# A change to a kernel

A Trainium2 kernel in Tile for eight cores. Each change is traced through the code before it is run; then its result is given, and at the end why.

## The inputs

From the reference program:

~~~python
D_MODEL = 1024
BATCH = 1
SEQ = 256
DEPTH = 2
GRID_W = 64
CTX_LEN = 256
RMS_EPS = 1e-6
N_MOD = 9
D_FF = 2816
POOL_WINDOWS = (2, 4, 8, 16)
POOL_GROUPS = len(POOL_WINDOWS)
POOL_DIM = D_MODEL // 2
POOL_GROUP_DIM = POOL_DIM // POOL_GROUPS
MLA_HEADS = D_MODEL // 128
QK_NOPE_DIM = 64
QK_ROPE_DIM = 32
QK_HEAD_DIM = QK_NOPE_DIM + QK_ROPE_DIM
V_HEAD_DIM = 64
Q_LORA_RANK = 768
KV_LORA_RANK = 256
ROPE_AXIS_DIM = QK_ROPE_DIM // 2
ROPE_THETA = 10000.0
ATTN_SCALE = 1.0 / math.sqrt(QK_HEAD_DIM)
QBLOCK = 128
AB_IN_DIM = POOL_DIM + Q_LORA_RANK + KV_LORA_RANK + QK_ROPE_DIM
AB_OUT_DIM = POOL_DIM + MLA_HEADS * V_HEAD_DIM
CONV_DIM = D_MODEL
CONV_WIDTH = 3
N_EVEN = (DEPTH + 1) // 2
N_ODD = DEPTH // 2
kernel_name = 'hybrid_pool_mla_shortconv_dit_block'
_drawn_inputs = setup_float32
def setup_float32(seed: int = 0) -> dict:
    key = jax.random.key(0)
    ks = jax.random.split(key, 24)
    def nrm(k, shape, scale):
        return jax.random.normal(k, shape, jnp.float32) * scale
    D, F = D_MODEL, D_FF
    return {
        'x': nrm(ks[0], (BATCH, SEQ, D), 1.0),
        'c': nrm(ks[1], (BATCH, D), 1.0),
        'ctx': nrm(ks[2], (BATCH, CTX_LEN, D), 1.0),
        'c_ctx': nrm(ks[3], (D,), 1.0),
        'norm_g': 1.0 + nrm(ks[4], (DEPTH, 3, D), 0.02),
        'w_mod': nrm(ks[5], (DEPTH, D, N_MOD * D), 0.5 * D ** -0.5),
        'b_mod': nrm(ks[6], (DEPTH, N_MOD * D), 0.02),
        'ffn_w_gate': nrm(ks[7], (DEPTH, 2, D, F), D ** -0.5),
        'ffn_w_up': nrm(ks[8], (DEPTH, 2, D, F), D ** -0.5),
        'ffn_w_down': nrm(ks[9], (DEPTH, 2, F, D), F ** -0.5),
        'ab_w_in': nrm(ks[10], (N_EVEN, D, AB_IN_DIM), D ** -0.5),
        'pool_w': nrm(ks[11], (N_EVEN, POOL_GROUPS, POOL_GROUP_DIM, POOL_GROUP_DIM), POOL_GROUP_DIM ** -0.5),
        'pool_scale': 1.0 + nrm(ks[12], (N_EVEN, POOL_DIM), 0.1),
        'q_norm_g': 1.0 + nrm(ks[13], (N_EVEN, Q_LORA_RANK), 0.02),
        'w_uq': nrm(ks[14], (N_EVEN, Q_LORA_RANK, MLA_HEADS * QK_HEAD_DIM), Q_LORA_RANK ** -0.5),
        'kv_norm_g': 1.0 + nrm(ks[15], (N_EVEN, KV_LORA_RANK), 0.02),
        'w_ukv': nrm(ks[16], (N_EVEN, KV_LORA_RANK, MLA_HEADS * (QK_NOPE_DIM + V_HEAD_DIM)), KV_LORA_RANK ** -0.5),
        'ab_w_out': nrm(ks[17], (N_EVEN, AB_OUT_DIM, D), AB_OUT_DIM ** -0.5),
        'conv_w_in': nrm(ks[18], (N_ODD, D, 3 * CONV_DIM), D ** -0.5),
        'conv_w': nrm(ks[19], (N_ODD, CONV_WIDTH, CONV_DIM), CONV_WIDTH ** -0.5),
        'conv_w_out': nrm(ks[20], (N_ODD, CONV_DIM, D), CONV_DIM ** -0.5),
        'final_norm_g': 1.0 + nrm(ks[21], (D,), 0.02),
    }
def setup_float32(seed=0):
    import zlib
    import numpy as np
    out = dict(_drawn_inputs(seed))
    spreads = {}
    factors = {'ctx': 4.654,
     'norm_g': 3.898,
     'q_norm_g': 8.0,
     'w_uq': 2.669,
     'kv_norm_g': 8.0,
     'final_norm_g': 2.765}
    for name, (base, spread) in spreads.items():
        noise = np.random.default_rng([zlib.crc32(name.encode()), seed]).standard_normal(out[name].shape)
        drawn = base * np.exp(spread * noise) if base else spread * noise
        out[name] = __import__('jax').numpy.asarray(drawn.astype(out[name].dtype))
    for name, factor in factors.items():
        out[name] = (out[name] * factor).astype(out[name].dtype)
    return out
def setup_inputs():
    return {k: jnp.asarray(v).astype(jnp.bfloat16) for k, v in setup_float32(0).items()}
~~~

## The kernel

This version passes the check below. Parts that the changes do not touch are left out, as marked.

~~~python
import math
import numpy as np
import ml_dtypes
from concourse import mybir
import concourse.bass as bass
BF = mybir.dt.bfloat16
FH = mybir.dt.float16
F32 = mybir.dt.float32
I32 = mybir.dt.int32
AF = mybir.ActivationFunctionType
ALU = mybir.AluOpType
AX = mybir.AxisListType
GROUPS = [list(range(8))]
ALL = ("core_a", "core_b", "hbm")
EPS = 1e-6
SCALE = 1.0 / math.sqrt(96.0)
FB = 2
W1, W2, WM = 16, 8, 12
T = 16
def input_shard_spec():
    return {
        "x": (None, ALL, None),
# ... lines 23 to 36 left out
def _perm():
    return np.array([32 * R + 16 * h + t for h in range(2) for R in range(8) for t in range(T)])
def _rope():
    tok = np.arange(256)
    f = np.power(np.float32(10000.0), -np.arange(0, 16, 2, dtype=np.float32) / np.float32(16))
    ar = (tok // 64)[:, None].astype(np.float32) * f
    ac = (tok % 64)[:, None].astype(np.float32) * f
    cos = np.concatenate([np.cos(ar), np.cos(ar), np.cos(ac), np.cos(ac)], 1)
    sin = np.concatenate([np.sin(ar), np.sin(ar), np.sin(ac), np.sin(ac)], 1)
    return cos.astype(np.float32), sin.astype(np.float32)
# ... lines 47 to 58 left out
    return np.repeat(out, 2, axis=0).reshape(8, 2, 128, 256).transpose(0, 2, 1, 3).astype(ml_dtypes.bfloat16)
def kernel(tc, ins, outs):
    E = mybir.EngineType
    with tc.manual_schedule(engines={E.PE, E.DVE, E.Activation, E.Pool, E.SP}):
        _body(tc, ins, outs)
def _body(tc, ins, outs):
    nc = tc.nc
    out = outs[0]
    P = 128
# ... lines 68 to 71 left out
    two = np.tile(np.eye(32), (2, 2))
    sel_d = nc.inline_tensor(np.concatenate([np.tile(np.eye(T), (8, 1)), np.concatenate([two, 0 * two], 0)], 1).astype(bf), name="c_sel")
# ... lines 74 to 76 left out
    tabs_d = nc.inline_tensor(np.ascontiguousarray(np.concatenate([qt, kt], 1)), name="c_tabs")
    hi = float(np.float32(EPS).astype(bf))
    with tc.sbuf_pool(name="sb", bufs=1) as sb, tc.psum_pool(name="ps", bufs=1) as pp:
        V, A, TE, G = nc.vector, nc.scalar, nc.tensor, nc.gpsimd
        def tile(shape, dt, name):
            return sb.tile(list(shape), dt, name=name)
        def rot(shape, dt, name, bufs=2):
            return sb.tile(list(shape), dt, name=name, tag=name, bufs=bufs)
        def ptile(shape, dt, tag):
            return pp.tile(list(shape), dt, name="ps_" + tag, tag=tag, bufs=2 if tag in "gu" else 1)
        def after(dma, ins_):
            tc.add_manual_dep(dma.ins, ins_.ins.name, mybir.DependencyInfo(mybir.DependencyClass.Sync, mybir.DependencyReason.DATA), reason="pace")
        shared = []
        def rtile(shape, dt, name):
            t = tile(shape, dt, name)
            shared.append(t)
            return t
        NMOD = (32, 64, 24, 24, 24, 24)
        r_mod = [rtile([P, 8, n], F32, f"r_mod{i}") for i, n in enumerate(NMOD)]
        NU, NR = 14, 14
        r_u = [rtile([P, 8, 8, T], FH, f"r_u{i}") for i in range(NU)]
        r_p = [[rtile([P, 512], FH, f"r_p{i}_{n}") for n in range(2)] for i in range(NR)]
        r_zq = [rtile([96, 8, P], FH, f"r_zq{h}") for h in range(2)]
        r_kv = [rtile([P, 8, 3, n * T], FH, f"r_kv{n}{i}") for i, n in ((0, 2), (1, 1), (2, 1))]
        r_ss = rtile([P, 8, 2], F32, "r_ss")
        r_fin = [rtile([P, 1024], BF, f"r_fin{h}") for h in range(2)]
        nsem = 6 + NU + 2 * NR + 2 + 3 + 1 + 2
        junk = tile([P, 256], BF, "junk")
        V.memset(junk[:, 0:1], 0.0)
        epsl = tile([2, 2 * P], BF, "epsl")
        V.memset(epsl[:, 0:P], EPS - hi)
        V.memset(epsl[0:1, 0:P], hi)
        V.memset(epsl[:, P:2 * P], 1.0)
# ... lines 110 to 117 left out
        A.dma_start(out=cc2[:, 1:2], in_=ins["c_ctx"][:].rearrange("(p o) -> p o", o=1))
# ... lines 119 to 122 left out
        def load_mod(w, l, k, c0, c1, step=1024):
            for c in range(c0, c1, step):
                nc.sync.dma_start(out=w[:, c:c + step], in_=ins["w_mod"][l, :, k * 3072 + c:k * 3072 + c + step])
        ident = tile([P, P], BF, "ident")
        A.activation(out=junk[:, 1:2], in_=junk[:, 0:1], func=AF.Silu)
        A.dma_start(out=ident[:], in_=ident_d[:, :])
        load_mod(wm0[0], 0, 0, 0, 2048)
# ... lines 130 to 134 left out
        A.activation(out=scf[:], in_=cc2[:], func=AF.Silu)
        sel = tile([P, 80], BF, "sel")
        def load_ffn(l, i, dd=512, pairs=""):
            wg = rot([P, 8, 352], BF, "wg", FB)
            wu = rot([P, 8, 352], BF, "wu", FB)
            wd = rot([P, 3, 1024], BF, "wd", FB)
            def gen():
                for w, src in ((wg, "ffn_w_gate"), (wu, "ffn_w_up")):
                    name = "gu"[w is wu]
                    cuts = [(q, 2) for q in range(0, 8, 2)] if name in pairs else [(q, 1) for q in range(8)]
                    if name == "u" and pairs == "U":
                        cuts = ((0, 2), (2, 2), (4, 1), (5, 1), (6, 1), (7, 1))
                    for q, kk in cuts:
                        yield nc.sync.dma_start(out=w[:, q:q + kk, :],
                                                in_=ins[src][l, i, q * P:(q + kk) * P, :].rearrange("(k p) f -> p k f", p=P))
                for c in range(0, 1024, dd):
                    for j in range(3):
                        m = P if j < 2 else 96
                        yield nc.sync.dma_start(out=wd[0:m, j, c:c + dd], in_=ins["ffn_w_down"][l, i, j * P:j * P + m, c:c + dd])
            return (wg, wu, wd), gen()
# ... lines 155 to 163 left out
        w_kv = tile([P, 8, 288], BF, "w_kv")
# ... lines 165 to 167 left out
        wukv = tile([P, 2, 128], BF, "wukv")
# ... lines 169 to 197 left out
        with tc.collective(replica_groups=GROUPS, shared_outs=[t[:] for t in shared], sems=nsem) as cc:
            sems = iter(cc.sems)
            def gather(dst, src, pattern, **sizes):
                s = next(sems)
                inc = cc.remote_dma_broadcast_einops(dst, src, remote_sem=s, repeat=pattern, sizes=sizes)
                cc.wait_inc(s, inc, acquire=[dst])
            def scatter(dst, src, pattern, **sizes):
                s = next(sems)
                inc = cc.remote_dma_broadcast_einops(dst, src, remote_sem=s, rearrange=pattern, sizes=sizes)
                cc.wait_inc(s, inc, acquire=[dst])
            iu, ip = iter(r_u), iter(r_p)
            FC = ((0, 128), (1, 128), (2, 96))
            t3 = lambda ap: ap.rearrange("p (r t) -> p r t", t=T)
            def bc8(ap, n=T):
                return ap.unsqueeze(2).to_broadcast([P, 8, n])
# ... lines 213 to 216 left out
            msend = [tile([P, n], F32, f"modsend{i}") for i, n in enumerate(NMOD)]
            def mod_mm(idx, w, at, cols, j0, j1, tag="u", defer=False):
                n = (j1 - j0) * cols
                pm = ptile([P, 2 * n], F32, tag)
                for j in range(j0, j1):
                    o = 2 * cols * (j - j0)
                    TE.matmul(pm[:, o:o + 2 * cols], w[:, j * P:(j + 1) * P], scv[:, 0:2 * cols], start=True, stop=True)
                f = lambda: V.tensor_reduce(out=msend[idx][:, at // 2:at // 2 + n], in_=pm[:].rearrange("p (n w) -> p n w", w=2), axis=AX.X, op=ALU.add)
                return f if defer else f()
            def mod_send(idx):
                gather(r_mod[idx][:], msend[idx][:], "R p f -> S p R f")
            def mod_sum(idx):
                md = tile([P, NMOD[idx]], F32, f"modsum{idx}")
                V.tensor_reduce(out=md[:], in_=r_mod[idx][:].rearrange("p r f -> p f r"), axis=AX.X, op=ALU.add)
                return md
            bT, last = {}, {}
            SH, GS, GT = {}, {}, {}
            def ss_coef(key, l, k, m):
                mb = tile([P, 16], F32, "mb" + "%d%d%s" % key)
                V.tensor_tensor(out=mb[:], in0=m, in1=bT[l][:, k * 24:k * 24 + 16], op=ALU.add)
                gs = tile([P, 8], F32, "gs" + "%d%d%s" % key)
                V.scalar_tensor_tensor(out=gs[:], in0=mb[:, 8:16], scalar=1.0, in1=ng(l, k), op0=ALU.add, op1=ALU.mult)
                GS[key], SH[key] = gs[:], mb[:, 0:8]
            def gate_coef(key, l, k, m, mul):
                g2 = tile([P, 8], F32, "gt" + "%d%d%s" % key)
                V.tensor_tensor(out=g2[:], in0=m, in1=bT[l][:, k * 24 + 16:k * 24 + 24], op=ALU.add)
                if mul != 1.0:
                    V.tensor_scalar(out=g2[:], in0=g2[:], scalar1=mul, scalar2=None, op0=ALU.mult)
                GT[key] = g2[:]
            def rsqrt(x, shape, fill=()):
                n = shape[1]
                fill = iter(fill)
# ... lines 249 to 260 left out
            def square(h):
                sq = rot([P, 8, T], BF, "sq", 4)
                V.tensor_tensor(out=sq[:], in0=h[:], in1=h[:], op=ALU.mult)
                return sq
            def mean_sq(sq):
                pms = ptile([P, T], F32, "st")
                TE.matmul(pms[:], epsl[:, 0:P], epsl[:, P:P + T], start=True, stop=False)
                for c in range(8):
                    TE.matmul(pms[:], ones[:], sq[:, c, :], start=False, stop=(c == 7))
                return pms
            def mean_sq2(sq):
                pms = ptile([P, 2 * T], F32, "st")
                TE.matmul(pms[:], epsl[:, 0:P], epsl[:, P:P + 2 * T], start=True, stop=False)
                for c in range(8):
                    TE.matmul(pms[:], ones[:], sq[:, c, :, :].rearrange("p a t -> p (a t)"), start=False, stop=(c == 7))
                return pms[:, 0:T], pms[:, T:2 * T]
            def stats(h):
                return mean_sq(square(h))
            def rs_b(rs):
                return rs[:].unsqueeze(1).to_broadcast([P, 8, T])
            def scaled(h, key):
                hg = rot([P, 8, T], F32, "hn", 4)
                V.tensor_tensor(out=hg[:], in0=h[:], in1=bc8(GS[key]), op=ALU.mult)
                return hg
            def norm_tail(*jobs, mid=None):
                last["own"] = []
                normed(*((hg[:], hg, pms) for hg, pms, key in jobs), mid=mid)
                out = []
                for hg, pms, key in jobs:
                    us = rot([P, 8, T], FH, "us", 4)
                    V.tensor_tensor(out=us[:], in0=hg[:], in1=bc8(SH[key]), op=ALU.add)
                    last["own"].append(us)
                    out.append(send_u(us))
                return out if len(jobs) > 1 else out[0]
            def norm_own(hg, pms, key):
                normed((hg[:], hg, pms))
                us = rot([P, 8, T], FH, "uo", 2)
                V.tensor_tensor(out=us[:], in0=hg[:], in1=bc8(SH[key]), op=ALU.add)
                return us
            def normed(*jobs, mid=None):
# ... lines 301 to 312 left out
                for i, (out, hg, pms) in enumerate(jobs):
                    V.scalar_tensor_tensor(out=out, in0=rs_b(q[i]), scalar=2.2825189, in1=hg[:], op0=ALU.add, op1=ALU.mult)
            def send_u(us):
                d = next(iu)
                gather(d[:].rearrange("p r c t -> p r (c t)"), us[:].rearrange("p c t -> p (c t)"), "R p f -> S p R f")
                return d
            def sum_up(d):
                y = ptile([P, 8, T], F32, "y")
                for c in range(8):
                    TE.matmul(y[:, c, :], d[c // 4][:, (c % 4) * P:(c % 4 + 1) * P], sel[:, 0:T], start=True, stop=True)
                return y
            def update(h, d, gkey):
                y = sum_up(d)
                tmp = rot([P, 8, T], F32, "tmp")
                V.tensor_tensor(out=tmp[:], in0=y[:], in1=bc8(GT[gkey]), op=ALU.mult)
                V.tensor_tensor(out=h[:], in0=h[:], in1=tmp[:], op=ALU.add)
            def down(pairs, n, tag="o"):
                po = ptile([P, 512], F32, "o%d" % n if tag == "o" else tag)
                for i, (a, b) in enumerate(pairs):
                    TE.matmul(po[:], a, b[:, n * 512:(n + 1) * 512], start=(i == 0), stop=(i == len(pairs) - 1))
                return po
            def push(po, n, d, eng):
                pt = rot([P, 512], FH, "part%d" % n)
                i = (A.copy if eng is A else V.tensor_copy)(out=pt[:], in_=po[:])
                scatter(d[n][:], pt[:], "R (S t) f -> S (R t) f", t=T)
                last["push"] = i
            class Half:
                def __init__(self, u, w, tag="y"):
                    self.tag = tag
                    self.u, (self.wg, self.wu, self.wd) = u, w
                    self.sg = rot([P, 3, P], F32, "sg")
                    self.hh = rot([P, 3, P], FH, "hh")
                def mm(self, ps, w, ch, m):
                    for k in range(8):
                        TE.matmul(t3(ps), w[:, k, ch * P:ch * P + m], self.u[:, :, k, :], start=(k == 0), stop=(k == 7))
                def g(self, a=0, b=3):
                    if a == 0:
                        self.pg = ptile([P, 3, P], F32, "g")
                    for ch, m in FC[a:b]:
                        self.mm(self.pg[0:m, ch, :], self.wg, ch, m)
                    if b == 3:
                        A.activation(out=self.sg[:, 0:2, :], in_=self.pg[:, 0:2, :], func=AF.Silu)
                        A.activation(out=self.sg[0:96, 2, :], in_=self.pg[0:96, 2, :], func=AF.Silu)
                def up(self):
                    self.up_mm(0)
                    self.up_mm(1)
                    self.up_hh()
                    self.up_mm(2)
                def up_mm(self, ch):
                    if ch == 0:
                        self.pu = ptile([P, 2, P], F32, "u")
                    if ch < 2:
                        self.mm(self.pu[:, ch, :], self.wu, ch, P)
                        return
                    pv = ptile([96, P], F32, self.tag)
                    self.mm(pv[:], self.wu, 2, 96)
                    V.scalar_tensor_tensor(out=self.hh[0:96, 2, :], in0=pv[:], scalar=1.0 / 16, in1=self.sg[0:96, 2, :],
                                           op0=ALU.mult, op1=ALU.mult)
                def up_hh(self):
                    V.scalar_tensor_tensor(out=self.hh[:, 0:2, :], in0=self.pu[:], scalar=1.0 / 16, in1=self.sg[:, 0:2, :],
                                           op0=ALU.mult, op1=ALU.mult)
                def down(self, d):
                    for n in range(2):
                        push(down([(self.hh[0:m, ch, :], self.wd[0:m, ch, :]) for ch, m in FC], n), n, d, A)
                def down_both(self, d):
                    po = [ptile([P, 512], F32, "o%d" % n) for n in range(2)]
                    for n, ch in ((0, 0), (0, 1), (1, 0), (0, 2), (1, 1), (1, 2)):
                        m = FC[ch][1]
                        TE.matmul(po[n][:], self.hh[0:m, ch, :], self.wd[0:m, ch, n * 512:(n + 1) * 512], start=(ch == 0), stop=(ch == 2))
                        if ch == 2:
                            push(po[n], n, d, A)
            def warm(n, tag="g", w=P):
                d = ptile([P, 512], F32, tag)
                for _ in range(n):
                    TE.matmul(d[:, 0:w], ones[:], warmer[:, 0:w], start=True, stop=True)
# ... lines 388 to 405 left out
            def mod0(j0, j1):
                for j in range(j0, j1):
                    TE.matmul(pm[:].rearrange("p a b c -> p (a b c)")[:, 4 * j:4 * j + 4], wm0[0][:, j * P:(j + 1) * P], scv[:, 0:4], start=True, stop=True)
            mod0(0, 8)
            st4 = ptile([P, 64], F32, "st")
# ... lines 411 to 430 left out
            def sum0(s, si):
                V.tensor_reduce(out=m0[s][:], in_=r_mod[0][:].rearrange("p r (f a) -> p a f r", a=2)[:, si], axis=AX.X, op=ALU.add)
# ... lines 433 to 450 left out
            H = {n: Half(u0[n], w_a0, "o1") for n, s in order}
# ... lines 452 to 463 left out
            wkr = tile([P, 8, 96], BF, "wkr")
            for b in range(2):
                o = 256 + 16 * b
                G.tensor_scalar(out=wkr[:, :, 16 * b:16 * b + 8], in0=w_kv[:, :, o + 8:o + 16], scalar1=-1.0, scalar2=None, op0=ALU.mult)
                G.tensor_copy(out=wkr[:, :, 16 * b + 8:16 * b + 16], in_=w_kv[:, :, o:o + 8])
                G.tensor_copy(out=wkr[:, :, 32 + 32 * b:64 + 32 * b], in_=w_kv[:, :, 256:288])
            H["gA"].up()
            H["gA"].down(rp["gA"])
            md1 = mod_sum(1)
            m1v = md1[:].rearrange("p (a b) -> p a b", b=2)
            def coefs1(s, si):
                gate_coef((0, 0, s), 0, 0, m1v[:, 0:8, si], 8.0)
                ss_coef((0, 1, s), 0, 1, m1v[:, 8:24, si])
            coefs1("h", 0)
            tabB = tile([P, 96], F32, "tabB")
            pt = ptile([P, 96], BF, "st")
            TE.transpose(pt[:], sB[:], ident[0:96, 0:96])
            V.tensor_copy(out=tabB[:], in_=pt[:])
            bT[1] = tabB[:, 0:72]
            kvg, gq = tabB[:, 80:82], tabB[0:96, 72:80]
            wq = tile([96, 8, P], FH, "wq")
            for k in range(8):
                A.activation(out=wq[:, k, 0:96], in_=wuq[:, k, :], func=AF.Copy, scale=gq[:, k:k + 1])
            for b in range(2):
                o = 64 + 16 * b
                G.tensor_scalar(out=wq[:, :, 96 + 16 * b:104 + 16 * b], in0=wq[:, :, o + 8:o + 16], scalar1=-1.0, scalar2=None, op0=ALU.mult)
                G.tensor_copy(out=wq[:, :, 104 + 16 * b:112 + 16 * b], in_=wq[:, :, o:o + 8])
            wk3 = tile([P, 3, P], FH, "wk3")
            G.memset(wk3[:], 0.0)
            G.tensor_copy(out=wk3[64:128, 2, 64:128], in_=identh[64:128, 64:128])
            wv = tile([P, 2, 64], FH, "wv")
            for k in range(2):
                A.activation(out=wk3[:, k, 0:64], in_=wukv[:, k, 0:64], func=AF.Copy, scale=kvg[:, k:k + 1])
                A.activation(out=wv[:, k, :], in_=wukv[:, k, 64:128], func=AF.Copy, scale=kvg[:, k:k + 1])
            sq2 = tile([P, 8, 2, T], BF, "sq2")
            hgs = []
            for i, n in enumerate(("hA", "hB")):
                update(hT[n], rp[n], (0, 0, "h"))
                V.tensor_tensor(out=sq2[:, :, i, :], in0=hT[n][:], in1=hT[n][:], op=ALU.mult)
                hgs.append(scaled(hT[n], (0, 1, "h")))
                H["gB"].g(i, i + 1)
            st2 = mean_sq2(sq2)
            H["gB"].g(2, 3)
            A.activation(out=junk[:, 1:2], in_=junk[:, 0:1], func=AF.Exp)
            uh = norm_tail((hgs[0], st2[0], (0, 1, "h")), (hgs[1], st2[1], (0, 1, "h")))
            uo = last["own"]
            H["gB"].up()
            coefs1("g", 1)
            update(hT["gA"], rp["gA"], (0, 0, "g"))
            sq = square(hT["gA"])
            hg = scaled(hT["gA"], (0, 1, "g"))
            H["gB"].down(rp["gB"])
            st = mean_sq(sq)
            kx = tile([P, 512], FH, "kx")
            vt = tile([P, 4, 64], FH, "vt")
            snd = []
            for n in (2, 1, 1):
                snd.append(tile([P, 3, n * T], FH, f"kvsend{len(snd)}"))
                G.memset(snd[-1][:], 0.0)
            class KV:
                def __init__(self, us, i):
                    self.us, self.i, self.n = us, i, len(us) * T
                def z(self, tag="g"):
                    n, own = self.n, self.i == 0
                    self.pz = ptile([P, 4, n], F32, tag)
                    a, b = ((0, 64), (32, 96))[not own]
                    rows = slice(0, 64) if own else slice(64, 128)
                    for j, u in enumerate(self.us):
                        at = slice(j * T, (j + 1) * T)
                        for c in range(2):
                            for k in range(8):
                                TE.matmul(self.pz[:, c, at], w_kv[:, k, c * P:(c + 1) * P], u[:, k, :], start=(k == 0), stop=(k == 7))
                        for k in range(8):
                            TE.matmul(self.pz[rows, 2, at], wkr[:, k, a:b], u[:, k, :], start=(k == 0), stop=(k == 7))
                    self.sq = tile([P, 2, n], BF, f"kvsq{self.i}")
                    A.activation(out=self.sq[:], in_=self.pz[:, 0:2, :], func=AF.Square)
                    self.hz = tile([P, 2, n], F32, f"kvhz{self.i}")
                    self.last = A.copy(out=self.hz[:], in_=self.pz[:, 0:2, :])
                    if own:
                        self.kt = tile([64, n], FH, "kvkt")
                        V.tensor_tensor(out=self.kt[:], in0=self.pz[0:64, 2, :], in1=ktab[:], op=ALU.mult)
                    else:
                        A.copy(out=snd[self.i][64:128, 2, :], in_=self.pz[64:128, 2, :])
                def ss(self, tag):
                    n = self.n
                    self.ps = ptile([P, n], F32, tag)
                    TE.matmul(self.ps[:], epsl[:, 0:P], epsl[:, P:P + n], start=True, stop=False)
                    for c in range(2):
                        TE.matmul(self.ps[:], ones4[:], self.sq[:, c, :], start=False, stop=(c == 1))
                    if self.i == 0:
                        TE.matmul(self.pz[64:128, 3, :], sel[0:64, 16:80], self.kt[:], start=True, stop=True)
                        A.copy(out=snd[0][64:128, 2, :], in_=self.pz[64:128, 3, :])
                def norm(self):
                    n = self.n
                    y, r, q = (tile([P, n], F32, f"kv{a}{self.i}") for a in "yrq")
                    yb = lambda t: t[:].unsqueeze(1).to_broadcast([P, 2, n])
                    V.tensor_scalar(out=y[:].bitcast(I32), in0=self.ps[:].bitcast(I32), scalar1=-0.5, scalar2=1594953728.0, op0=ALU.mult, op1=ALU.add)
                    V.tensor_tensor(out=r[:], in0=self.ps[:], in1=y[:], op=ALU.mult)
                    V.tensor_tensor(out=self.hz[:], in0=self.hz[:], in1=yb(y), op=ALU.mult)
                    V.tensor_tensor(out=r[:], in0=r[:], in1=y[:], op=ALU.mult)
                    V.scalar_tensor_tensor(out=q[:], in0=r[:], scalar=-2.2533052, in1=r[:], op0=ALU.add, op1=ALU.mult)
                    V.scalar_tensor_tensor(out=snd[self.i][:, 0:2, :], in0=yb(q), scalar=2.2825189, in1=self.hz[:], op0=ALU.add, op1=ALU.mult)
                    gather(r_kv[self.i][:].rearrange("p r c t -> p r (c t)"), snd[self.i][:].rearrange("p c t -> p (c t)"), "R p f -> S p R f")
                def keys(self, tag):
                    r, n, o = r_kv[self.i], self.n, (0, 256, 384)[self.i]
                    pk = ptile([P, 8, n], F32, tag)
                    for c in range(3):
                        TE.matmul(pk[:], wk3[:, c, :], r[:, :, c, :], start=(c == 0), stop=(c == 2))
                    A.copy(out=kx[:, o:o + 8 * n], in_=pk[:].rearrange("p r t -> p (r t)"))
                def gap(self):
                    n = self.n
                    self.zv = tile([P, 2, 8, n], FH, f"kvzv{self.i}")
                    A.copy(out=self.zv[:], in_=r_kv[self.i][:, :, 0:2, :].rearrange("p r c t -> p c r t"))
                def vals(self, tag):
                    n, o = self.n, (0, 256, 384)[self.i]
                    nb, z = 8 * n // P, self.zv[:].rearrange("p c r t -> p c (r t)")
                    pv = ptile([P, nb, 64], F32, tag)
                    for b in range(nb):
                        for c in range(2):
                            TE.matmul(pv[:, b, :], z[:, c, b * P:(b + 1) * P], wv[:, c, :], start=(c == 0), stop=(c == 1))
                    A.copy(out=vt[:, o // P:o // P + nb, :], in_=pv[:])
            zp = tile([P, 2, P], FH, "zp")
            zw = tile([P, 2, 64], FH, "zw")
            def zq(h):
                pz = ptile([96, P], F32, "o%d" % h)
                for k in range(8):
                    TE.matmul(t3(pz[:]), w_q[:, k, :], uh[h][:, :, k, :], start=(k == 0), stop=(k == 7))
                zs = rot([96, P], FH, "zqs")
                A.copy(out=zs[:], in_=pz[:])
                gather(r_zq[h][:], zs[:], "R p f -> S p R f")
                sq = rot([96, P], BF, "sqq")
                A.activation(out=sq[:], in_=pz[:], func=AF.Square)
                return sq
            sss = tile([P, 2], F32, "sss")
            def ssq(*sq):
                ps = ptile([P, 2], F32, "y")
                for h in range(2):
                    TE.matmul(ps[:, h:h + 1], sq[h][:], ones4[0:96, 0:1], start=True, stop=True)
                return ps
            def ssq_send(ps):
                i = V.tensor_copy(out=sss[:], in_=ps[:])
                gather(r_ss[:], sss[:], "R p f -> S p R f")
                return i
            def pool_z(h):
                pz = ptile([P, P], F32, "u")
                for k in range(8):
                    TE.matmul(t3(pz[:]), w_pl[:, k, :], uh[h][:, :, k, :], start=(k == 0), stop=(k == 7))
                A.copy(out=zp[:, h, :], in_=pz[:])
            def pool_w():
                pw = ptile([P, 2, 64], F32, "o1")
                for h in range(2):
                    TE.matmul(pw[:, h, :], zp[:, h, :], wpool[:], start=True, stop=True)
                A.copy(out=zw[:], in_=pw[:])
# ... lines 617 to 619 left out
            def load_l1(k, n=384):
                wm1[k] = rot([P, 3072], BF, "wm", 3)
                for c in range(0, 3072, n):
                    yield nc.sync.dma_start(out=wm1[k][:, c:c + n], in_=ins["w_mod"][1, :, k * 3072 + c:k * 3072 + c + n])
            def load_more():
                yield nc.sync.dma_start(out=wpool[:], in_=ins["pool_w"][0, 0])
                yield nc.sync.dma_start(out=band[:], in_=band_d[bass.ds(pid, 1), :, :, :].rearrange("o p h f -> (o p) h f"))
                yield nc.sync.dma_start(out=wo[0:64, :], in_=ins["ab_w_out"][0, bass.ds(pid * 64 + 512, 64), :])
                yield nc.sync.dma_start(out=wo[64:128, :], in_=ins["ab_w_out"][0, bass.ds(pid * 64, 64), :])
            def load_conv():
                for j in range(3):
                    n = 2 if j == 2 else 1
                    for k in range(0, 8, n):
                        yield nc.sync.dma_start(out=wci[:, k:k + n, j, :], in_=ins["conv_w_in"][0, k * P:(k + n) * P, bass.ds(pid * 128 + j * 1024, 128)]
                                                .rearrange("(k p) f -> p k f", p=P))
            def load_wco():
                for c in (0, 512):
                    yield nc.sync.dma_start(out=wco[:, c:c + 512], in_=ins["conv_w_out"][0, :, c:c + 512])
            def run(gen, n=99, gate=None):
                for i in range(n):
                    dma = next(gen, None)
                    if dma is None:
                        return
                    if gate is not None and i == 0:
                        after(dma, gate)
            KH = KV(uo, 0)
            KH.z()
            sqA = zq(0)
            sqB = zq(1)
            ug = [norm_own(hg, st, (0, 1, "g"))]
            gate_coef((0, 1, "h"), 0, 1, m1v[:, 24:32, 0], 1.0)
            KH.ss("y")
            KH.norm()
            ps = ssq(sqA, sqB)
            KG0 = KV(ug, 1)
            KG0.z()
            ssq_send(ps)
            pool_z(0)
            KG0.ss("o1")
            update(hT["gB"], rp["gB"], (0, 0, "g"))
            sq, hg = square(hT["gB"]), scaled(hT["gB"], (0, 1, "g"))
            KG0.norm()
            pool_z(1)
            stB = mean_sq(sq)
            ycat = tile([P, 256], FH, "ycat")
            qx = tile([P, 256], FH, "qx")
            def q_of(h):
                pq = ptile([P, P], F32, "u")
                for c in range(8):
                    TE.matmul(pq[:], wq[:, c, :], r_zq[h][:, c, :], start=(c == 0), stop=(c == 7))
                return lambda: V.tensor_tensor(out=qx[:, h * P:(h + 1) * P], in0=pq[:], in1=qtab[:, h * P:(h + 1) * P], op=ALU.mult)
            q0 = q_of(0)
            ug.append(norm_own(hg, stB, (0, 1, "g")))
            q0()
            q_of(1)()
            def rs_q():
                a = tile([P, 4, 2], F32, "ssum")
                G.tensor_tensor(out=a[:], in0=r_ss[:, 0:4, :], in1=r_ss[:, 4:8, :], op=ALU.add)
                G.tensor_tensor(out=a[:, 0:2, :], in0=a[:, 0:2, :], in1=a[:, 2:4, :], op=ALU.add)
                x = tile([P, 2], F32, "rsqx")
                G.tensor_tensor(out=x[:], in0=a[:, 0, :], in1=a[:, 1, :], op=ALU.add)
                G.tensor_scalar(out=x[:], in0=x[:], scalar1=1.0 / 3.0 / SCALE / SCALE, scalar2=EPS / SCALE / SCALE, op0=ALU.mult, op1=ALU.add)
                y = tile([P, 2], F32, "rsqy")
                G.tensor_scalar(out=y[:].bitcast(I32), in0=x[:].bitcast(I32), scalar1=-0.5, scalar2=1594953728.0, op0=ALU.mult, op1=ALU.add)
                r = tile([P, 2], F32, "rsqr")
                G.tensor_tensor(out=r[:], in0=x[:], in1=y[:], op=ALU.mult)
                G.tensor_tensor(out=r[:], in0=r[:], in1=y[:], op=ALU.mult)
                G.tensor_scalar(out=x[:], in0=r[:], scalar1=-2.2533052, scalar2=None, op0=ALU.add)
                G.tensor_tensor(out=r[:], in0=x[:], in1=r[:], op=ALU.mult)
                G.tensor_scalar(out=r[:], in0=r[:], scalar1=2.2825189, scalar2=None, op0=ALU.add)
                G.tensor_tensor(out=r[:], in0=r[:], in1=y[:], op=ALU.mult)
                return [r[:, 0:1], r[:, 1:2]]
            s_ps, pr, ri, prT, mx = {}, {}, {}, {}, {}
            def scores(h):
                s_ps[h] = ptile([P, 512], F32, "g")
                TE.matmul(s_ps[h][:], qx[:, h * P:(h + 1) * P], kx[:], start=True, stop=True)
            def smax(h):
                mx[h] = tile([P, 1], F32, f"mx{h}")
                V.reduce_max(out=mx[h][:], in_=s_ps[h][:], axis=AX.X)
            def soft(h):
                nmx = tile([P, 1], F32, f"nmx{h}")
                V.scalar_tensor_tensor(out=nmx[:], in0=mx[h][:], scalar=-1.0, in1=rsq[h], op0=ALU.mult, op1=ALU.mult)
                pr[h] = tile([P, 512], FH, f"pr{h}")
                sm = tile([P, 1], F32, f"sm{h}")
                A.activation(out=pr[h][:], in_=s_ps[h][:], func=AF.Exp, bias=nmx[:], scale=rsq[h], accum_out=sm[:])
                ri[h] = (sm, tile([P, 1], F32, f"ri{h}"))
            def prob(h):
                V.reciprocal(out=ri[h][1][:], in_=ri[h][0][:])
                V.tensor_scalar(out=pr[h][:], in0=pr[h][:], scalar1=ri[h][1][:], scalar2=None, op0=ALU.mult)
                pT = ptile([P, 4, P], FH, "u")
                for j in range(4):
                    TE.transpose(pT[:, j, :], pr[h][:, j * P:(j + 1) * P], identh[:])
                return pT
            def prob_ev(h, pT):
                prT[h] = tile([P, 4, P], FH, f"prT{h}")
                V.tensor_copy(out=prT[h][:], in_=pT[:])
            def pv(h):
                o_ps = ptile([64, P], F32, ("y", "st")[h])
                for j in range(4):
                    TE.matmul(o_ps[:], vt[:, j, :], prT[h][:, j, :], start=(j == 0), stop=(j == 3))
                A.copy(out=ycat[0:64, h * P:(h + 1) * P], in_=o_ps[:])
            def proj(h, eng):
                for n in range(2):
                    push(down([(ycat[:, h * P:(h + 1) * P], wo[:])], n, "og"[h]), n, d[h], eng[n])
            KH.keys("o0")
            KG1 = KV(ug[1:], 2)
            KG1.z()
            run(load_more(), gate=KG1.last)
            w_b0, g_b0 = load_ffn(0, 1, pairs="gu")
            run(g_b0)
            run(load_l1(0, 768))
            KG0.keys("o1")
            KH.gap()
            KG0.gap()
            KG1.ss("y")
            rsq = rs_q()
            KG1.norm()
            mod_mm(2, wm0[2], 0, 1, 0, 24, "st")
            mod_send(2)
            warm(12, "u")
            KH.vals("y")
            KG0.vals("st")
            KG1.keys("o1")
            scores(0)
            smax(0)
            scores(1)
            KG1.gap()
            soft(0)
            smax(1)
            soft(1)
            KG1.vals("y")
            warm(8, "o0")
            pT0 = prob(0)
            pool_w()
            pT1 = prob(1)
            py = ptile([64, 256], F32, "o0")
            for h in range(2):
                TE.matmul(py[:], zw[:, h, :], band[:, h, :], start=(h == 0), stop=(h == 1))
            A.activation(out=ycat[64:128, :], in_=py[:], func=AF.Copy, scale=tabB[0:64, 85:86])
            d = [next(ip), next(ip)]
            prob_ev(0, pT0)
# ... lines 761 to 767 left out
            proj(1, (A, V))
            warm(14, "o0")
            w_a1, g_a1 = load_ffn(1, 0, dd=256, pairs="g")
            run(g_a1, 4, gate=last["push"])
            run(load_l1(1))
            run(g_a1)
            run(load_conv())
            run(load_l1(2, 256))
            run(load_wco())
            w_b1, g_b1 = load_ffn(1, 1)
            A.activation(out=junk[:, 1:2], in_=junk[:, 0:1], func=AF.Silu)
            HN = ("hA", "hB")
            class Late:
                def __init__(self, d, gkey, key, n="hB"):
                    self.d, self.gkey, self.key, self.n = d, gkey, key, n
                def a(self):
                    update(hT[self.n], self.d, self.gkey)
                    self.sq, self.hg = square(hT[self.n]), scaled(hT[self.n], self.key)
                def b(self):
                    self.st = mean_sq(self.sq)
                def c(self, mid=None):
                    return norm_tail((self.hg, self.st, self.key), mid=mid)
# ... lines 790 to 801 left out
            def late_mod(k):
                def f():
                    mod_mm(3 + k, wm1[k], 0, 1, 0, 24)
                    mod_send(3 + k)
                    warm(6)
                return f
            def late_coefs(k):
                def f():
                    md = mod_sum(3 + k)
                    ss_coef((1, k, "h"), 1, k, md[:, 0:16])
                    gate_coef((1, k, "h"), 1, k, md[:, 16:24], 64.0 if k == 1 else 8.0)
                return f
            def ffn_stage(us, w, gkey, key, late, mid=None, end=None, first=True, L=Late):
                X = Half(us[0], w)
# ... lines 816 to 834 left out
                Y = Half(us[1], w)
                Y.g()
                LA = L(d[0], gkey, key, "hA")
# ... lines 838 to 893 left out
            yb = tile([P, 2, P], FH, "yb")
# ... lines 895 to 897 left out
                yc.append(ptile([P, P], F32, ("st", "y")[h]))
# ... lines 899 to 910 left out
            for n, ap in (("g", GT[(1, 2, "h")]), ("f", fg)):
                wide[n] = tile([P, 8, T], F32, "wide_" + n)
                G.tensor_copy(out=wide[n][:], in_=bc8(ap))
            def rows(tag, i, *aps):
                ps = ptile([P, len(aps), P], F32, tag)
                for j, ap in enumerate(aps):
                    TE.transpose(ps[:, j, :], ap.rearrange("p c t -> p (c t)"), identf[:])
                A.copy(out=rT[:, i:i + len(aps), :], in_=ps[:])
# ... lines 919 to 930 left out
            class Fin:
                def __init__(self, d, gkey, key, n="hB"):
                    self.d, self.n, self.h = d, n, HN.index(n)
                def a(self):
                    y = ptile([P, P], F32, "g")
                    for c in range(8):
                        TE.matmul(y[:], selw[:, 112 - T * c:240 - T * c], self.d[c // 4][:, (c % 4) * P:(c % 4 + 1) * P], start=(c == 0), stop=(c == 7))
                    t, self.hg = (tile([P, P], F32, f"{n}{self.h}") for n in ("ft", "fg"))
                    self.ss = tile([P, 1], F32, f"fss{self.h}")
                    V.tensor_tensor(out=t[:], in0=y[:], in1=rh["g"], op=ALU.mult)
                    V.tensor_tensor(out=t[:], in0=t[:], in1=rh[self.n], op=ALU.add)
                    V.scalar_tensor_tensor(out=self.hg[:], in0=t[:], scalar=1.0, in1=t[:], op0=ALU.mult, op1=ALU.mult, accum_out=self.ss[:])
                    V.tensor_tensor(out=self.hg[:], in0=t[:], in1=rh["f"], op=ALU.mult)
                def b(self):
                    self.st = ptile([P, 1], F32, "st")
                    TE.matmul(self.st[:], epsl[:, 0:P], epsl[:, P:P + 1], start=True, stop=False)
                    TE.matmul(self.st[:], selm[:].rearrange("p c t -> p (c t)"), self.ss[:], start=False, stop=True)
# ... lines 948 to 964 left out
~~~

## The check

Each version is built for the chip and then run in the instruction-level simulator with its race detector on. The run must end, and the outputs must be finite and agree with the reference within bounds. A version can fail by a data race, a semaphore race, a deadlock, NaN or inf, wrong values, a read of memory that it has not written, or a refusal by the build. The simulator fills memory that was never written with NaN and refuses most reads of bytes that still belong to an earlier tile. Tile gives a tile its slot at its first write; tiles of one tag take their slots in the order in which the code first writes them, while other ready work may be reordered; a deadlock over slots is found when the kernel is built. The race detector takes semaphore waits and drains, with what follows from them, as order. Queue order serves between TensorE's matmuls and transposes, except in the row-tile case below; on another engine it does not order a compute instruction's write after an earlier compute instruction's read, whatever the distance. It also counts as data races, when nothing orders them, two engines on one PSUM bank and 32-partition quadrant, reads included; two matmuls from different row tiles of one tiling mode into one bank and quadrant; and two Pool instructions in which different Q7 cores both read or both write the same 16 partitions, the cores being counted from each operand's start partition. A wait on an engine's compute instruction covers its earlier compute instructions. Most reads of SBUF or PSUM bytes last written under another tensor's name are refused, padding included.

## Change 1, to the kernel above

~~~diff
--- before.py
+++ after.py
@@ -97,10 +97,10 @@
         r_u = [rtile([P, 8, 8, T], FH, f"r_u{i}") for i in range(NU)]
         r_p = [[rtile([P, 512], FH, f"r_p{i}_{n}") for n in range(2)] for i in range(NR)]
         r_zq = [rtile([96, 8, P], FH, f"r_zq{h}") for h in range(2)]
-        r_kv = [rtile([P, 8, 3, n * T], FH, f"r_kv{n}{i}") for i, n in ((0, 2), (1, 1), (2, 1))]
+        r_kv = [rtile([P, 8, 3, n * T], FH, f"r_kv{n}{i}") for i, n in ((0, 2), (1, 2))]
         r_ss = rtile([P, 8, 2], F32, "r_ss")
         r_fin = [rtile([P, 1024], BF, f"r_fin{h}") for h in range(2)]
-        nsem = 6 + NU + 2 * NR + 2 + 3 + 1 + 2
+        nsem = 6 + NU + 2 * NR + 2 + 2 + 1 + 2
         junk = tile([P, 256], BF, "junk")
         V.memset(junk[:, 0:1], 0.0)
         epsl = tile([2, 2 * P], BF, "epsl")
@@ -492,9 +492,6 @@
             G.memset(wk3[:], 0.0)
             G.tensor_copy(out=wk3[64:128, 2, 64:128], in_=identh[64:128, 64:128])
             wv = tile([P, 2, 64], FH, "wv")
-            for k in range(2):
-                A.activation(out=wk3[:, k, 0:64], in_=wukv[:, k, 0:64], func=AF.Copy, scale=kvg[:, k:k + 1])
-                A.activation(out=wv[:, k, :], in_=wukv[:, k, 64:128], func=AF.Copy, scale=kvg[:, k:k + 1])
             sq2 = tile([P, 8, 2, T], BF, "sq2")
             hgs = []
             for i, n in enumerate(("hA", "hB")):
@@ -514,32 +511,36 @@
             hg = scaled(hT["gA"], (0, 1, "g"))
             H["gB"].down(rp["gB"])
             st = mean_sq(sq)
+            for k in range(2):
+                A.activation(out=wk3[:, k, 0:64], in_=wukv[:, k, 0:64], func=AF.Copy, scale=kvg[:, k:k + 1])
+                A.activation(out=wv[:, k, :], in_=wukv[:, k, 64:128], func=AF.Copy, scale=kvg[:, k:k + 1])
             kx = tile([P, 512], FH, "kx")
             vt = tile([P, 4, 64], FH, "vt")
             snd = []
-            for n in (2, 1, 1):
+            for n in (2, 2):
                 snd.append(tile([P, 3, n * T], FH, f"kvsend{len(snd)}"))
                 G.memset(snd[-1][:], 0.0)
             class KV:
-                def __init__(self, us, i):
-                    self.us, self.i, self.n = us, i, len(us) * T
-                def z(self, tag="g"):
-                    n, own = self.n, self.i == 0
-                    self.pz = ptile([P, 4, n], F32, tag)
+                def __init__(self, i):
+                    self.i, self.n = i, 2 * T
+                    self.pz = ptile([P, 4, 2 * T], F32, "g")
+                def z(self, j, u):
+                    own = self.i == 0
                     a, b = ((0, 64), (32, 96))[not own]
                     rows = slice(0, 64) if own else slice(64, 128)
-                    for j, u in enumerate(self.us):
-                        at = slice(j * T, (j + 1) * T)
-                        for c in range(2):
-                            for k in range(8):
-                                TE.matmul(self.pz[:, c, at], w_kv[:, k, c * P:(c + 1) * P], u[:, k, :], start=(k == 0), stop=(k == 7))
+                    at = slice(j * T, (j + 1) * T)
+                    for c in range(2):
                         for k in range(8):
-                            TE.matmul(self.pz[rows, 2, at], wkr[:, k, a:b], u[:, k, :], start=(k == 0), stop=(k == 7))
+                            TE.matmul(self.pz[:, c, at], w_kv[:, k, c * P:(c + 1) * P], u[:, k, :], start=(k == 0), stop=(k == 7))
+                    for k in range(8):
+                        TE.matmul(self.pz[rows, 2, at], wkr[:, k, a:b], u[:, k, :], start=(k == 0), stop=(k == 7))
+                def zev(self):
+                    n = self.n
                     self.sq = tile([P, 2, n], BF, f"kvsq{self.i}")
                     A.activation(out=self.sq[:], in_=self.pz[:, 0:2, :], func=AF.Square)
                     self.hz = tile([P, 2, n], F32, f"kvhz{self.i}")
                     self.last = A.copy(out=self.hz[:], in_=self.pz[:, 0:2, :])
-                    if own:
+                    if self.i == 0:
                         self.kt = tile([64, n], FH, "kvkt")
                         V.tensor_tensor(out=self.kt[:], in0=self.pz[0:64, 2, :], in1=ktab[:], op=ALU.mult)
                     else:
@@ -553,19 +554,24 @@
                     if self.i == 0:
                         TE.matmul(self.pz[64:128, 3, :], sel[0:64, 16:80], self.kt[:], start=True, stop=True)
                         A.copy(out=snd[0][64:128, 2, :], in_=self.pz[64:128, 3, :])
-                def norm(self):
+                def norm(self, fill=()):
                     n = self.n
+                    fill = iter(fill)
                     y, r, q = (tile([P, n], F32, f"kv{a}{self.i}") for a in "yrq")
                     yb = lambda t: t[:].unsqueeze(1).to_broadcast([P, 2, n])
-                    V.tensor_scalar(out=y[:].bitcast(I32), in0=self.ps[:].bitcast(I32), scalar1=-0.5, scalar2=1594953728.0, op0=ALU.mult, op1=ALU.add)
-                    V.tensor_tensor(out=r[:], in0=self.ps[:], in1=y[:], op=ALU.mult)
-                    V.tensor_tensor(out=self.hz[:], in0=self.hz[:], in1=yb(y), op=ALU.mult)
-                    V.tensor_tensor(out=r[:], in0=r[:], in1=y[:], op=ALU.mult)
-                    V.scalar_tensor_tensor(out=q[:], in0=r[:], scalar=-2.2533052, in1=r[:], op0=ALU.add, op1=ALU.mult)
-                    V.scalar_tensor_tensor(out=snd[self.i][:, 0:2, :], in0=yb(q), scalar=2.2825189, in1=self.hz[:], op0=ALU.add, op1=ALU.mult)
+                    for f in (lambda: V.tensor_scalar(out=y[:].bitcast(I32), in0=self.ps[:].bitcast(I32), scalar1=-0.5, scalar2=1594953728.0, op0=ALU.mult, op1=ALU.add),
+                              lambda: V.tensor_tensor(out=r[:], in0=self.ps[:], in1=y[:], op=ALU.mult),
+                              lambda: V.tensor_tensor(out=self.hz[:], in0=self.hz[:], in1=yb(y), op=ALU.mult),
+                              lambda: V.tensor_tensor(out=r[:], in0=r[:], in1=y[:], op=ALU.mult),
+                              lambda: V.scalar_tensor_tensor(out=q[:], in0=r[:], scalar=-2.2533052, in1=r[:], op0=ALU.add, op1=ALU.mult),
+                              lambda: V.scalar_tensor_tensor(out=snd[self.i][:, 0:2, :], in0=yb(q), scalar=2.2825189, in1=self.hz[:], op0=ALU.add, op1=ALU.mult)):
+                        f()
+                        for g in fill:
+                            g()
+                            break
                     gather(r_kv[self.i][:].rearrange("p r c t -> p r (c t)"), snd[self.i][:].rearrange("p c t -> p (c t)"), "R p f -> S p R f")
                 def keys(self, tag):
-                    r, n, o = r_kv[self.i], self.n, (0, 256, 384)[self.i]
+                    r, n, o = r_kv[self.i], self.n, 256 * self.i
                     pk = ptile([P, 8, n], F32, tag)
                     for c in range(3):
                         TE.matmul(pk[:], wk3[:, c, :], r[:, :, c, :], start=(c == 0), stop=(c == 2))
@@ -575,7 +581,7 @@
                     self.zv = tile([P, 2, 8, n], FH, f"kvzv{self.i}")
                     A.copy(out=self.zv[:], in_=r_kv[self.i][:, :, 0:2, :].rearrange("p r c t -> p c r t"))
                 def vals(self, tag):
-                    n, o = self.n, (0, 256, 384)[self.i]
+                    n, o = self.n, 256 * self.i
                     nb, z = 8 * n // P, self.zv[:].rearrange("p c r t -> p c (r t)")
                     pv = ptile([P, nb, 64], F32, tag)
                     for b in range(nb):
@@ -642,25 +648,26 @@
                         return
                     if gate is not None and i == 0:
                         after(dma, gate)
-            KH = KV(uo, 0)
-            KH.z()
             sqA = zq(0)
             sqB = zq(1)
             ug = [norm_own(hg, st, (0, 1, "g"))]
             gate_coef((0, 1, "h"), 0, 1, m1v[:, 24:32, 0], 1.0)
-            KH.ss("y")
-            KH.norm()
-            ps = ssq(sqA, sqB)
-            KG0 = KV(ug, 1)
-            KG0.z()
-            ssq_send(ps)
             pool_z(0)
-            KG0.ss("o1")
+            ssq_send(ssq(sqA, sqB))
             update(hT["gB"], rp["gB"], (0, 0, "g"))
             sq, hg = square(hT["gB"]), scaled(hT["gB"], (0, 1, "g"))
-            KG0.norm()
-            pool_z(1)
+            KH = KV(0)
+            KH.z(0, uo[0])
             stB = mean_sq(sq)
+            KH.z(1, uo[1])
+            KG = KV(1)
+            ug.append(norm_own(hg, stB, (0, 1, "g")))
+            KH.zev()
+            KG.z(0, ug[0])
+            KH.ss("y")
+            KG.z(1, ug[1])
+            KG.zev()
+            KH.norm()
             ycat = tile([P, 256], FH, "ycat")
             qx = tile([P, 256], FH, "qx")
             def q_of(h):
@@ -668,27 +675,16 @@
                 for c in range(8):
                     TE.matmul(pq[:], wq[:, c, :], r_zq[h][:, c, :], start=(c == 0), stop=(c == 7))
                 return lambda: V.tensor_tensor(out=qx[:, h * P:(h + 1) * P], in0=pq[:], in1=qtab[:, h * P:(h + 1) * P], op=ALU.mult)
-            q0 = q_of(0)
-            ug.append(norm_own(hg, stB, (0, 1, "g")))
-            q0()
-            q_of(1)()
             def rs_q():
-                a = tile([P, 4, 2], F32, "ssum")
-                G.tensor_tensor(out=a[:], in0=r_ss[:, 0:4, :], in1=r_ss[:, 4:8, :], op=ALU.add)
-                G.tensor_tensor(out=a[:, 0:2, :], in0=a[:, 0:2, :], in1=a[:, 2:4, :], op=ALU.add)
-                x = tile([P, 2], F32, "rsqx")
-                G.tensor_tensor(out=x[:], in0=a[:, 0, :], in1=a[:, 1, :], op=ALU.add)
-                G.tensor_scalar(out=x[:], in0=x[:], scalar1=1.0 / 3.0 / SCALE / SCALE, scalar2=EPS / SCALE / SCALE, op0=ALU.mult, op1=ALU.add)
-                y = tile([P, 2], F32, "rsqy")
-                G.tensor_scalar(out=y[:].bitcast(I32), in0=x[:].bitcast(I32), scalar1=-0.5, scalar2=1594953728.0, op0=ALU.mult, op1=ALU.add)
-                r = tile([P, 2], F32, "rsqr")
-                G.tensor_tensor(out=r[:], in0=x[:], in1=y[:], op=ALU.mult)
-                G.tensor_tensor(out=r[:], in0=r[:], in1=y[:], op=ALU.mult)
-                G.tensor_scalar(out=x[:], in0=r[:], scalar1=-2.2533052, scalar2=None, op0=ALU.add)
-                G.tensor_tensor(out=r[:], in0=x[:], in1=r[:], op=ALU.mult)
-                G.tensor_scalar(out=r[:], in0=r[:], scalar1=2.2825189, scalar2=None, op0=ALU.add)
-                G.tensor_tensor(out=r[:], in0=r[:], in1=y[:], op=ALU.mult)
-                return [r[:, 0:1], r[:, 1:2]]
+                x, y, r, q, z = (tile([P, 2], F32, "rq_" + n) for n in "xyrqz")
+                return [z[:, 0:1], z[:, 1:2]], (
+                    lambda: V.tensor_reduce(out=x[:], in_=r_ss[:].rearrange("p r h -> p h r"), axis=AX.X, op=ALU.add),
+                    lambda: V.tensor_scalar(out=x[:], in0=x[:], scalar1=1.0 / 3.0 / SCALE / SCALE, scalar2=EPS / SCALE / SCALE, op0=ALU.mult, op1=ALU.add),
+                    lambda: V.tensor_scalar(out=y[:].bitcast(I32), in0=x[:].bitcast(I32), scalar1=-0.5, scalar2=1594953728.0, op0=ALU.mult, op1=ALU.add),
+                    lambda: V.tensor_tensor(out=r[:], in0=x[:], in1=y[:], op=ALU.mult),
+                    lambda: V.tensor_tensor(out=r[:], in0=r[:], in1=y[:], op=ALU.mult),
+                    lambda: V.scalar_tensor_tensor(out=q[:], in0=r[:], scalar=-2.2533052, in1=r[:], op0=ALU.add, op1=ALU.mult),
+                    lambda: V.scalar_tensor_tensor(out=z[:], in0=q[:], scalar=2.2825189, in1=y[:], op0=ALU.add, op1=ALU.mult))
             s_ps, pr, ri, prT, mx = {}, {}, {}, {}, {}
             def scores(h):
                 s_ps[h] = ptile([P, 512], F32, "g")
@@ -721,33 +717,34 @@
             def proj(h, eng):
                 for n in range(2):
                     push(down([(ycat[:, h * P:(h + 1) * P], wo[:])], n, "og"[h]), n, d[h], eng[n])
-            KH.keys("o0")
-            KG1 = KV(ug[1:], 2)
-            KG1.z()
-            run(load_more(), gate=KG1.last)
+            q0 = q_of(0)
+            KG.ss("st")
+            q1 = q_of(1)
+            rsq, steps = rs_q()
+            KG.norm(steps)
+            steps[-1]()
+            q0()
+            q1()
+            run(load_more(), gate=KG.last)
             w_b0, g_b0 = load_ffn(0, 1, pairs="gu")
             run(g_b0)
             run(load_l1(0, 768))
-            KG0.keys("o1")
-            KH.gap()
-            KG0.gap()
-            KG1.ss("y")
-            rsq = rs_q()
-            KG1.norm()
+            pool_z(1)
             mod_mm(2, wm0[2], 0, 1, 0, 24, "st")
             mod_send(2)
+            KH.keys("o1")
+            KH.gap()
+            KH.vals("y")
             warm(12, "u")
-            KH.vals("y")
-            KG0.vals("st")
-            KG1.keys("o1")
+            KG.keys("o0")
             scores(0)
             smax(0)
             scores(1)
-            KG1.gap()
+            KG.gap()
             soft(0)
             smax(1)
             soft(1)
-            KG1.vals("y")
+            KG.vals("y")
             warm(8, "o0")
             pT0 = prob(0)
             pool_w()
~~~

### Trace

1. The hunks, in order.
 - `r_kv`: three receive tiles (widths 32, 16, 16) become two of width 32. `nsem` has `3` replaced by `2`.
 - The four `A.activation` writes of `wk3`/`wv` move from before the hA/hB update to after `st = mean_sq(sq)`.
 - `snd`: three send tiles become two of [128,3,32].
 - `KV`: the constructor takes an index and allocates `pz` (tag `g`). `z(j, u)` does the matmuls for one half. `zev` does the evacuation.
 - `norm(fill)` interleaves caller closures. `keys`/`vals` use `o = 256 * self.i`.
 - The driver: `pool_z(0)` and `ssq_send` come earlier, KH after the gB update, and one `KG` covers both context halves.
 - `rs_q` moves from Pool to VectorE as seven closures.
 - The later driver: `q_of`, `KG.ss("st")`, `KG.norm(steps)`, `pool_z(1)`, vals, and keys on new tags.

2. Semaphores. Each `gather` or `scatter` takes one `next(sems)`. The KV gathers are now `KH.norm` and `KG.norm`, two calls. `nsem` drops from three to two for them. The other terms (6, NU, 2·NR, 2, 1, 2) keep their callers: `zq` twice, `ssq_send` once, `mod_send(2)` once. Every core runs the same text, so the moved `next(sems)` calls pair alike on all cores. The count agrees.

3. `pz` in PSUM. [128,4,32] F32 is 512 bytes per partition, within one 2 KiB bank. KH.z(0) writes columns 0:16 of chunks 0, 1, 2, and KH.z(1) writes columns 16:32. Does a later `start=True` damage an earlier group? The Trainium skill's PSUM page says that the flag clears written bits over the bank and quadrants, not data. Each eight-matmul group runs to `stop` before the next begins in that bank. The `mean_sq(sq)` between the two z calls goes to tag `st`, another bank. No open group loses its bits.

4. Is everything in `pz` that is read also written? `zev` reads `pz[:, 0:2, :]`, which both halves fill. For KH, V reads `pz[0:64, 2, :]`, and `rows` is 0:64. For KG, A reads `pz[64:128, 2, :]`, and `rows` is 64:128. `pz[64:128, 3, :]` is written in `KH.ss` before its copy. `KH.zev()` follows `KH.z(1, uo[1])`, and `KG.zev()` follows `KG.z(1, ug[1])`.

5. Tag `g`, two slots. The first-write order is H["gB"].pg, KH.pz, KG.pz, scores(0), scores(1). KG.pz first waits for an older tile, whose last reader is a Silu or an earlier copy. scores(0) needs KH.pz, whose last reader is the `A.copy` in `KH.ss`. scores(1) needs KG.pz, whose last readers are in `KG.zev`. Both readers precede in code and depend on nothing later.

6. Tag `st`, one slot: mean_sq gA, mean_sq gB, KG.ss, mod_mm(2), pv(1). Could TE wait on a V instruction that waits on a later TE one? mean_sq gB waits for `norm_own` of gA, which is earlier on V. KG.ss waits for `norm_own` of gB, which needs stB and hg. mod_mm waits for the second operation of `KG.norm`. That operation sits behind `steps[0]`, which waits for `r_ss`. `ssq_send` is issued far earlier on every core and needs only `zq`. No cycle forms.

7. Tag `y`, one slot: ssq, sum_up for gB, KH.ss, KH.vals, KG.vals, pv(0). ssq is read by `ssq_send`'s V copy before the V instructions of `update`. KH.ss waits for update's multiply. KH.vals waits for `KH.norm`, which is on V ahead of `KG.norm`. KG.vals waits for KH.vals' A copy. Each reader precedes its successor.

8. Tag `u`, two slots: gB.pu, pool_z(0), q0, q1, pool_z(1), warm, pT0, pT1. q0 takes pu's slot and q1 takes pool_z(0)'s, whose reader is an A copy. pool_z(1) needs the V read made by `q0()`. On V that comes after `KG.norm` and `steps[-1]()`. `KG.norm` needs `KG.ss`, which TE issues between q_of(0) and q_of(1), so ahead of pool_z(1). This is the tightest chain, and TE never needs to pass a stalled instruction to free V. warm needs the `q1()` read, also ahead.

9. Tags `o0`, `o1`: zq(0) then KG.keys, and zq(1) then KH.keys, each [128,8,32] F32, 1024 bytes. warm, `py` and `pool_w` follow after the A copies. The six tags hold 2+2+1+1+1+1 = 8 banks, as many as exist.

10. The A queue: zq copies, pool_z(0) copy, KH.zev, KH.ss copy, KG.zev, pool_z(1) copy, keys. The KH.ss copy waits for the `self.kt` matmul, and `kt` waits on V behind `norm_own` of gB. That norm needs stB, issued by TE before KH.z(1), and hg from `update`, which waits for scattered gB parts. The pushes of gB are earlier on A on every core. The printed lines give no loop; `normed` is partly left out.

11. `norm(fill)`. Six functions run; after each, `for g in fill: g(); break` takes one item from the iterator. So steps[0] to steps[5] run inside `KG.norm`, and `steps[-1]()` is steps[6]. Does anything run twice or not at all? Seven closures, seven calls. `KH.norm()` has empty fill. The six operations match the removed lines.

12. `rs_q` arithmetic. Old: r = x·y·y, then ((r−2.2533052)·r + 2.2825189)·y. New: q = (r−2.2533052)·r, z = (q+2.2825189)·y. The reduction of `r_ss` as `p h r` over X sums eight ranks per half, as the old tree did. All operands are SBUF F32, or I32 views of it, starting at partition 0, legal on VectorE. `r_ss` is acquired by `wait_inc` in `gather`, and the generated dependencies follow the reader to V as they do for `r_mod`. `rsq` views z, written by steps[6], before `soft(0)` reads it.

13. Key and value order. For KG, `kx[:, 256:512]` now runs (rank, half, t) instead of half-major. `vals` uses the same `(r t)` flattening: b=0 and 1 go to `vt` rows 2 and 3. `prT` chunk j meets `vt[:, j, :]`, so keys and values agree, and softmax does not depend on their order. Pooling uses `zp` from `uh`, which is not reordered.

14. Send data. `snd[1]` is memset by Pool in full, then A writes rows 64:128 of chunk 2 and V writes chunks 0 and 1. The gather moves 96 elements into `r_kv[1]`'s [128,8,96] view. Shapes match KH's.

15. Moved reads. `wk3` has its Pool memset before the A writes, and its first read, `KH.keys`, comes long after. `uo` holds two of four `us` slots, with no new `us` before KH.z. `ug` uses two of two `uo` slots, both live until KG.z. `KG.last` is set in `zev` before `run(load_more(), gate=KG.last)`. `zp[:, 1, :]` is written before `pool_w`.

16. PSUM bank sharing. In `KH.zev`, A reads chunks 0:2 and V reads chunk 2 of one bank; Tile orders same-bank accesses of two engines within a tensor. The `kt` matmul uses 64 rows against full-row matmuls in the same bank, but it depends on V's read, which follows all of them. Nothing unordered appears.

17. Weighing. No failing access was found. The riskiest new wait is `pool_z(1)` on `q0()` behind the `r_ss` wait. It is closed by `ssq_send(ssq(sqA, sqB))` standing before the gB update on every core. The remaining doubt lies in the lines left out. The forecast is a pass.

Verdict before the run: it passes the check (chance of passing: 87 in 100).

### Result

The version passed the check.

## Why change 1 passed

A near version deadlocked:

~~~text
concourse.bass_interp.DeadlockException: Deadlock detected!
Tile ps_y_938 (needed by I-939, InstMatmult from kernel.py::322) is waiting for a slot of tag 'y' of pool 'ps' (bufs=1); all of that tag's slots are held by ps_y_935.
If the tiles on a line above must be live at the same time, raise bufs= for their tag or give some of them another tag.
Core 0, ins I-940, InstMatmult from kernel.py::322 deadlocked waiting for instruction I-939, InstMatmult from kernel.py::322 to start in instruction I-940
Core 0, ins I-941, InstMatmult from kernel.py::322 deadlocked waiting for instruction I-939, InstMatmult from kernel.py::322 to start in instruction I-941
[cut]
~~~

From that version to this one:

~~~diff
--- before.py
+++ after.py
@@ -654,8 +654,7 @@
             gate_coef((0, 1, "h"), 0, 1, m1v[:, 24:32, 0], 1.0)
             pool_z(0)
-            ps = ssq(sqA, sqB)
+            ssq_send(ssq(sqA, sqB))
             update(hT["gB"], rp["gB"], (0, 0, "g"))
             sq, hg = square(hT["gB"]), scaled(hT["gB"], (0, 1, "g"))
-            ssq_send(ps)
             KH = KV(0)
             KH.z(0, uo[0])
~~~

The easiest place to break is tag `y`, which `ptile` gives one slot. `ssq` puts its two-column tile there with `ps = ptile([P, 2], F32, "y")`, and the next `y` tile is the one that `sum_up` allocates inside `update(hT["gB"], rp["gB"], (0, 0, "g"))`. Its first matmul needs the slot that the `ssq` tile holds until `V.tensor_copy(out=sss[:], in_=ps[:])` has read it. Here `ssq_send(ssq(sqA, sqB))` stands before `update`, so the copy precedes `update`'s VectorE work and needs only matmuls already issued.

In the near version `ssq_send(ps)` came after `update`, `square` and `scaled`. The freeing copy then stood behind `update`'s multiply, the multiply needed `sum_up`'s matmul, and that matmul needed the slot. The message shows a `y` tile first written by I-939 waiting while ps_y_935 holds the only slot, with I-940 and I-941 queued behind it. Line 322 of kernel.py, counted in the printed kernel, is the `TE.matmul` of `sum_up`, so ps_y_938 is a `sum_up` tile. The two numbers between ps_y_935 and ps_y_938 fit the two matmuls of `ssq`, where `sum_up` has eight, and moving only the `ssq` copy cleared the fault, so ps_y_935 is the `ssq` tile.

The rule comes from the message and the code: with bufs=1, and with the engine's order fixed by `tc.manual_schedule` as here, the last read of a tile must not stand, on its engine, behind work that needs the tag's next tile. The kernel before the change kept it by calling `ssq_send(ps)` ahead of the gB `update`.

The trace in hindsight. Step 7 decided it: it lists the `y` tiles in order and finds the `ssq` tile read by "V copy before the V instructions of `update`", exactly the order that the near version reverses. Step 17 picks the same line, but for the `pool_z(1)` chain through `q0()`; the near message instead blocks at the first `y` matmul, well before `pool_z(1)`.



Step 10 rested partly on the left-out body of `normed`, and steps 15 and 17 on what stands in unprinted lines. The pass settles for the simulator the doubts about the A queue, tag `u` and the `st` chain; it shows nothing about a chip.

To carry over. When a change moves the VectorE read of a PSUM tile whose tag has one slot, list the tag's next tile and check that the read does not stand behind VectorE work that needs it.
